# A change to a kernel

A Trainium2 kernel in raw Bass. Each change is traced through the code before it is run; then its result is given, and at the end why.

## The inputs

From the reference program:

~~~python
D_MODEL = 2048
BATCH = 1
SEQ = 256
DEPTH = 1
HEAD_DIM = 128
N_ATTN_HEADS = 8
ATTN_WIDTH = N_ATTN_HEADS * HEAD_DIM
N_CONV_GROUPS = 8
CONV_CH = N_CONV_GROUPS * HEAD_DIM
MIX_WIDTH = ATTN_WIDTH + CONV_CH
IN_COLS = 3 * ATTN_WIDTH + 2 * CONV_CH
CONV_K = 31
MOBA_BLOCK = 256
MOBA_TOPK = 3
Q_CHUNK = 128
D_FF = -(-8 * D_MODEL // (3 * 256)) * 256
N_MOD = 6
RMS_EPS = 1e-6
LN_EPS = 1e-5
NEG_INF = -1e30
CHUNK = 64
N_META = 16
D_ATTN = D_MODEL // 2
ATTN_HEADS = D_ATTN // HEAD_DIM
POOL_WINDOWS = (2, 4, 8, 16)
N_POOL_GROUPS = len(POOL_WINDOWS)
D_POOL = D_MODEL // 2
POOL_GROUP_DIM = D_POOL // N_POOL_GROUPS
D_FF_2 = 11 * D_MODEL // 4
CONV_WIDTH = 3
Q_BLOCK = 128
EPS = 1e-6
SPLIT_SIZES = (D_ATTN, D_ATTN, D_ATTN, ATTN_HEADS, D_POOL, D_MODEL, D_MODEL)
SPLIT_IDX = tuple(int(i) for i in np.cumsum(SPLIT_SIZES)[:-1])
D_IN = sum(SPLIT_SIZES)
F_OFF = 3 * D_ATTN
_drawn_inputs = setup_inputs
def setup_inputs(seed=0):
    out = dict(first_inputs(seed))
    for name, value in second_inputs(seed + 1).items():
        if name != "x":
            out[name + "_2"] = value
    return out
def setup_inputs(seed=0):
    import zlib
    import numpy as np
    out = dict(_drawn_inputs(seed))
    spreads = {}
    factors = {'mix_pre_g': 7.378,
     'mix_post_g': 7.185,
     'conv_b': 4.908,
     'conv_ln_g': 7.377,
     'conv_ln_b': 8.0,
     'ffn_pre_g': 5.957,
     'ffn_post_g': 7.903,
     'mix_pre_g_2': 3.217,
     'mix_post_g_2': 11.642,
     'ffn_pre_g_2': 9.057,
     'ffn_conv_b_2': 21.383,
     'ffn_post_g_2': 65.15}
    for name, (base, spread) in spreads.items():
        noise = np.random.default_rng([zlib.crc32(name.encode()), seed]).standard_normal(out[name].shape)
        drawn = base * np.exp(spread * noise) if base else spread * noise
        out[name] = __import__('jax').numpy.asarray(drawn.astype(out[name].dtype))
    for name, factor in factors.items():
        out[name] = (out[name] * factor).astype(out[name].dtype)
    return out
~~~

## The kernel

This version passes the check below. Parts that the changes do not touch are left out, as marked.

~~~python
import numpy as np
import concourse.bass as bass
from concourse import mybir
from contextlib import ExitStack, contextmanager
D = 2048
KT = D // 128
SEQ, META = 256, 16
ALL = SEQ + META
LIVE0 = META - 2
LIVE = ALL - LIVE0
HD, HEADS = 128, 8
DA = HD * HEADS
AT = DA // 128
CONV_K = 31
F = 5632
FT = F // 128
CHUNK = 512
NCHUNK = F // CHUNK
# ... lines 19 to 21 left out
RING = 4
# ... lines 23 to 28 left out
FFN_HALVES = NCHUNK * 24
HALVES = 112 + FFN_HALVES + 2 + 64 + 96 + 2 + 32 + FFN_HALVES
POOL_X = [kt % 3 != 2 and kt < KT - 1 for kt in range(KT)]
ADA_ROW = [(2, a) for a in range(KT)] + [(3 + r // 3, 3 * b + r % 3) for b in range(4) for r in range(6)] \
    + [(3 + r // 4, 12 + r % 4) for r in range(8)] + [(5, a) for a in range(KT)]
ADA_RING = 4
# ... lines 35 to 41 stand in the diff
        self.c, self.i, self.per, self.c0 = start, None, 0, 0
    def enter(self, i, per):
        self.i, self.per, self.c0 = i, per, self.c
    def leave(self, trips):
        assert self.c - self.c0 == self.per, (self.c - self.c0, self.per)
        self.c, self.i = self.c0 + self.per * trips, None
    def at(self, mult=1, add=0):
        base = self.c * mult + add
        return base if self.i is None or not self.per else self.i * (self.per * mult) + base
    def div(self, d, mult, add):
        base = (self.c // d) * mult + add
        if self.i is None or not self.per:
            return base
        assert self.per % d == 0
        return self.i * (self.per // d * mult) + base
    def mod(self, d):
        assert self.i is None or self.per % d == 0
        return self.c % d
    def next(self, n=1, mult=1, add=0):
        self.c += n
        return self.at(mult, add)
class Banks:
    def __init__(self):
        self.had, self.pair, self.read = [Count(), Count()], 0, None
# ... lines 66 to 70 left out
        b, self.read = self.bank(), self.had[self.pair].at(1, 2)
# ... lines 72 to 80 left out
def loop(eng, trips, *counts):
    flat = []
    for c, per in counts:
        if isinstance(c, Banks):
            flat += [(c.had[0], (per + 1) // 2), (c.had[1], per // 2)]
        else:
            flat.append((c, per))
    counts = flat
    with eng.Fori(0, trips) as i:
        for c, per in counts:
            c.enter(i, per)
        yield i
    for c, _ in counts:
        c.leave(trips)
def ds(start, size=1):
    return bass.ds(start, size)
def build(nc, tokens, params, conv_taps, f_bias, ada_w, w_in, w_out, w_gate, w_up, w_down, w_in_2, w_f_2,
# ... lines 98 to 101 left out
    with ctx:
        base = (nc.sbuf_base + 31) // 32 * 32
        sizes = dict(raw=RING * 4096, hi=RING * 4096, lo=RING * 4096, xt=KT * ALL * 4,
                     hhi=KT * ALL * 4, hlo=KT * ALL * 4, r1=KT * ALL * 4, r2=38400, r3=40960)
        at, region = 0, {}
# ... lines 107 to 119 left out
        def sem(name):
            return ctx.enter_context(nc.semaphore(name))
# ... lines 122 to 131 left out
        y1 = place("y1", "hhi", 0, [128, KT, ALL])
# ... lines 133 to 142 left out
        acc_b = place("acc_b", "r2", 27136, [128, D])
# ... lines 144 to 159 left out
        ada_raw = place("ada_raw", "r3", 0, [128, ADA_RING, D])
        acc = place("acc", "r3", ADA_RING * 8192, [128, D])
# ... lines 162 to 174 left out
        mask = sb("mask", [128, QSUM])
# ... lines 176 to 179 left out
        cact = sb("cact", [128, KT])
# ... lines 181 to 200 left out
        bank_free = [sem(f"bank_free{n}") for n in range(4)]
        c_loaded, rows_loaded = sem("c_loaded"), sem("rows_loaded")
        consts = sem("consts")
        cact_ready = sem("cact_ready")
# ... lines 205 to 214 stand in the diff
        coef_ready = sem("coef_ready")
        sq_ready = sem("sq_ready")
        sq_used = sem("sq_used")
# ... lines 218 to 223 left out
        h_ready = sem("h_ready")
# ... lines 225 to 227 left out
        y_zero = sem("y_zero")
# ... lines 229 to 233 left out
        s_done = sem("s_done")
        v_done = sem("v_done")
        soft = sem("soft")
# ... lines 237 to 260 left out
        def _(sp):
            halves = Count()
            def half(src):
                slot = halves.mod(RING)
                sp.wait_ge(lo_ready, halves.at(1, 1))
                sp.dma_start(raw[:, slot].rearrange("p t n -> p (t n)"), src).then_inc(raw_loaded[slot], 16)
# ... lines 267 to 277 left out
            for part in (1, 0):
                with loop(sp, 4, (pre, 4)) as i:
                    rows = [sp.snap(i * 512 + n * 128) for n in range(4)]
                    for n in range(4):
                        slot = pre.mod(4)
                        sp.wait_ge(pre_used, pre.at(1, 1))
                        sp.dma_start(ada_pre[:, slot], ada_w[ds(rows[n], 128), part * D:(part + 1) * D])\
                          .then_inc(pre_loaded[slot], 16)
# ... lines 286 to 300 left out
            def ffn(gate, up, up0, down):
                for n in range(2):
                    k_tiles(gate, n)
                for n in range(2):
                    k_tiles(up, up0 + n)
                with loop(sp, NCHUNK - 1, (halves, 24)) as i:
                    gates = [sp.snap(i * 2 + 2 + n) for n in range(2)]
                    ups = [sp.snap(i * 2 + up0 + 2 + n) for n in range(2)]
                    chunk = sp.snap(i)
                    for n in gates:
                        k_tiles(gate, n)
                    down_rows(down, chunk)
                    for n in ups:
                        k_tiles(up, n)
                down_rows(down, NCHUNK - 1)
# ... lines 316 to 345 left out
            for j in range(4):
                for kt in range(4 * j, 4 * j + 4):
                    wait_x(sp, kt, 3, x_ready, x_added)
                sp.dma_start(out[:, 4 * j:4 * j + 4, :], xt[:, 4 * j:4 * j + 4, SB]).then_inc(stored, 16)
            sp.wait_ge(stored, 64)
        @block.gpsimd
        def _(gp):
            gp.memset(ident[:, :], 0.0).then_inc(consts, 1)
            gp.memset(ones[:, :], 1.0).then_inc(consts, 1)
            gp.memset(eps[:, 0:1], 1e-6).then_inc(consts, 1)
            gp.memset(eps[:, 1:2], 1e-5).then_inc(consts, 1)
            gp.wait_ge(consts, 4)
            gp.affine_select(out=ident[:, :], in_=ident[:, :], compare_op=ALU.not_equal, fill=1.0,
                             base=0, pattern=[[-1, 128]], channel_multiplier=1).then_inc(consts, 1)
            gp.memset(mask[:, :], 0.0).then_inc(consts, 1)
            gp.wait_ge(consts, 6)
            m = mask[:, 0:512].rearrange("p (j k) -> p j k", j=2)
            gp.affine_select(out=m, in_=m, compare_op=ALU.is_ge, fill=NEG, base=0,
                             pattern=[[128, 2], [-1, SEQ]], channel_multiplier=1).then_inc(consts, 1)
            def ada_load(a):
                slot, (part, kt) = ADA_SLOT[a], ADA_ROW[a]
# ... lines 367 to 373 stand in the diff
                for kt in range(KT):
                    if POOL_X[kt]:
                        gp.wait_ge(y_scaled, n * KT + kt + 1)
                        gp.tensor_tensor(xt[:, kt, cols], xt[:, kt, cols], src[:, kt, cols], ALU.add).then_inc(x_added, 1)
            def sum_squares(before, width):
                for kt in range(KT):
                    gp.wait_ge(sq_ready, before + kt + 1)
                    if kt == 0:
                        gp.tensor_copy(rstd[:, 0:width], sq[:, 0, 0:width]).then_inc(sq_used, 1)
                    else:
                        gp.wait_ge(sq_used, before + kt)
                        gp.tensor_tensor(rstd[:, 0:width], rstd[:, 0:width], sq[:, kt % 2, 0:width], ALU.add)\
                          .then_inc(sq_used, 1)
# ... lines 387 to 414 stand in the diff
            gp.memset(mask[:, :], 0.0).then_inc(consts, 1)
            gp.memset(u2[:, :, 0:META], 0.0).then_inc(pads, 1)
            gp.memset(lf[0][:, 0:256], 0.0).then_inc(pads, 1)
            gp.memset(lf[1][:, 0:256], 0.0).then_inc(pads, 1)
            gp.wait_ge(consts, 8)
            for j in range(3):
                m = mask[0:QT, QO[j]:QO[j] + QW[j]]
                gp.affine_select(out=m, in_=m, compare_op=ALU.is_ge, fill=NEG, base=LIVE0 + QT * j,
                                 pattern=[[-1, QW[j]]], channel_multiplier=1).then_inc(consts, 1)
            gp.tensor_scalar(pick[:, :], ident[0:HEADS, 0:HEADS], -1.0 / SCALE, 0.0, ALU.mult, ALU.add)\
              .then_inc(consts, 1)
            gp.wait_ge(consts, 12)
            with loop(gp, 4) as i:
                gp.wait_ge(s_done, i * 2 + HEADS)
                for o in range(2):
                    gp.tensor_copy(sel[:, o, :], pick[:, ds(i * 2 + o)].to_broadcast([HEADS, QT]))\
# ... lines 431 to 433 left out
            gp.wait_ge(h_ready, 4 * KT)
            gp.memset(y[:, :, SB], 0.0).then_inc(y_zero, 1)
# ... lines 436 to 438 left out
        def _(act):
            halves, done, banks = Count(), Count(RING), Banks()
            def convert():
                if halves.i is None and halves.c >= HALVES:
                    return
                slot = halves.mod(RING)
                act.wait_ge(raw_loaded[slot], halves.div(RING, 16, 16))
                act.wait_ge(half_used, halves.at(1, 1))
                act.activation(w_hi[:, slot], raw[:, slot], ACT.Copy).then_inc(hi_ready, 1)
# ... lines 448 to 466 left out
            act.activation(cact[:, :], ccol, ACT.Silu).then_inc(cact_ready, 1)
            act.wait_ge(rows_loaded, 64)
            sqs, terms = Count(), Count()
            def square(src, cols, kt):
                if sqs.c >= 2:
                    act.wait_ge(sq_used, sqs.at(1, -1))
# ... lines 473 to 482 left out
            def squares_of_sums(src, cols, first, n_halves):
                for o in range(2):
                    act.wait_ge(bank_free[first + o], banks.read)
                    square(src, cols, n_halves + o)
            def root(width, n=D, summed=None):
                if summed is None:
                    act.wait_ge(sq_used, sqs.at())
                else:
                    act.wait_ge(sum_ready, summed)
                act.activation(stat[:, 0:width], bank[:, B_N, 0:width], ACT.Sqrt, scale=1.0 / n,
                               bias=eps[:, 0:1] if n == D else eps[:, 1:2]).then_inc(root_ready, 1)
            def h_tile(kt, cols, shift=None):
                act.wait_ge(term_ready, terms.next())
                if shift is None:
                    act.activation(h_hi[:, kt, cols], y[:, kt, cols], ACT.Copy).then_inc(h_hi_ready, 1)
# ... lines 498 to 503 left out
            cens = Count()
            squares(xt, SB)
            act.wait_ge(consts, 5)
            root(SEQ)
            act.wait_ge(mod_ready, 2)
            for kt in range(KT):
# ... lines 510 to 526 stand in the diff
                        for o in range(2):
                            act.wait_ge(bank_free[2 + o], banks.free())
                            act.activation(sigg[:, o], bank[:, b + o, 0:SEQ], ACT.Sigmoid).then_inc(bank_free[b + o], 1)
                done.next(4)
                banks.close()
            vs, masked, pts, outs = Count(), Count(), Count(), Count()
            def exps(sm, tiles, v_parts):
                act.wait_ge(v_done, vs.next())
                for dst, src in v_parts:
                    act.activation(dst, src, ACT.Copy).then_inc(v_copied, 1)
                act.wait_ge(p_masked, masked.next())
                for rows, o, w, j in tiles:
                    act.activation(sm[0:rows, o:o + w], sm[0:rows, o:o + w], ACT.Exp, bias=mx[0:rows, j:j + 1],
                                   accum_out=rs[0:rows, j:j + 1]).then_inc(p_exp, 1)
            def copy_pt(parts):
                act.wait_ge(pt_done, pts.next())
                for dst, src in parts:
                    act.activation(dst, src, ACT.Copy).then_inc(pt_copied, 1)
            def round_out(a_hi, head, width):
                act.wait_ge(o_done, outs.next())
                act.activation(a_hi[:, ds(head), 0:width], bank[:, B_P:B_P + 1, 0:width], ACT.Copy).then_inc(o_hi, 1)
            def attend(n, pair, sm, exp_tiles, v_parts, pt_parts, a_hi, width):
                if n == 4:
                    copy_pt(pt_parts)
                if n == 5:
                    round_out(a_hi, pair * 2, width)
                    act.wait_ge(v_done, vs.at(1, 1))
                if n in (2, 6):
                    exps(sm, exp_tiles, v_parts)
                if n == 8:
                    copy_pt(pt_parts)
                if n == 9:
                    round_out(a_hi, pair * 2 + 1, width)
# ... lines 560 to 566 stand in the diff
                    if pair is not None:
                        attend1(n, pair)
                    if n in (5, 8, 11):
                        act.wait_ge(half_used, done.next(4))
                        b = banks.close()
# ... lines 572 to 584 stand in the diff
                    attend1(n, 3)
                if n == 8:
                    attend1(9, 3)
                if 1 <= n <= 8:
                    act.wait_ge(half_used, done.next(1))
                    b = banks.close()
# ... lines 591 to 599 stand in the diff
                    root(SEQ, DA)
                    for t in range(AT):
                        act.wait_ge(ln_term, t + 1)
                        act.activation(cv[:, t, :], cv[:, t, :], ACT.Silu, bias=lnb[:, t:t + 1]).then_inc(ln_silu, 1)
                        act.wait_ge(ln_silu, t + 1)
                        act.activation(c_hi[:, t, SB], cv[:, t, :], ACT.Copy).then_inc(mix_hi, 1)
            done.next(8)
            for _ in range(8):
                banks.close()
            for j in range(8):
                convert()
                convert()
                if j:
                    squares_of_sums(y1, SB, b, 2 * j - 2)
# ... lines 614 to 621 left out
            taps, gelus, hids = Count(), Count(), Count()
            def gate1(i, b, t):
                for o in range(2):
                    act.activation(sg[:, t + o], bank[:, b + o, 0:SEQ], ACT.Silu).then_inc(bank_free[b + o], 1)
            def up1(i, b, t):
                for o in range(2):
                    act.wait_ge(bank_free[b + o], banks.read)
                    act.activation(hid_hi[:, t + o], hid[:, t + o], ACT.Copy).then_inc(hid_hi_ready, 1)
            def tap(dst, i, b, t, first):
                for o in range(2):
                    ch = i * 4 + (t + o + first)
                    act.activation(dst[:, t + o:t + o + 1, :], bank[:, b + o:b + o + 1, 0:SEQ], ACT.Identity,
                                   scale=pcol[:, 4, ds(ch)], bias=pcol[:, 3, ds(ch)]).then_inc(tap_ready, 1)
            def gate2(i, b, t):
                tap(sg, i, b, t, 0)
                for o in range(2):
                    act.wait_ge(bank_free[b + o], banks.read)
                    act.activation(sg[:, t + o], sg[:, t + o], ACT.Gelu_apprx_tanh).then_inc(gelu_ready, 1)
            def up2(i, b, t):
                tap(va, i, b, t, FT)
# ... lines 642 to 664 stand in the diff
                    if j:
                        squares_of_sums(y, SB, b, 2 * j - 2)
                    done.next(1)
# ... lines 668 to 674 stand in the diff
            def forget_gates(step):
                if step == 0:
                    act.wait_ge(half_used, done.next(2))
                    act.wait_ge(mod_ready, 6)
# ... lines 679 to 684 left out
                if step == 2:
                    act.activation(sc_in[:, :], sc_in[:, :], ACT.Exp, scale=-1.0).then_inc(f_step, 1)
                if step == 3:
                    act.activation(sc_in[:, :], sc_in[:, :], ACT.Ln, bias=1.0).then_inc(f_step, 1)
            every = slice(0, ALL)
            attend2 = lambda n, pair: attend(
# ... lines 691 to 720 left out
            def gate(dst, bias, tile):
                b = banks.close()
                for o in range(2):
                    act.activation(dst[:, o:o + 1], bank[:, b + o:b + o + 1, 0:LIVE], ACT.Sigmoid,
                                   bias=bias[:, ds(tile + o)]).then_inc(bank_free[b + o], 1)
            for n in range(10):
# ... lines 727 to 731 left out
                if 1 <= n <= 8:
                    act.wait_ge(d_ready, n)
                    act.activation(d_hi[:, n - 1], sq[:, (n - 1) % 2, 0:LIVE], ACT.Copy).then_inc(d_hi_ready, 1)
# ... lines 735 to 739 left out
            for g in range(4):
# ... lines 741 to 744 left out
                for o in range(2):
                    t = 2 * g + o
                    act.wait_ge(d_lo_ready if t < 2 else pl_lo_ready, AT if t < 2 else t - 1)
                    act.activation(sq[:, t % 2, 0:LIVE], bank[:, b + o, 0:LIVE], ACT.Copy, scale=pscale[:, t:t + 1])\
                       .then_inc(bank_free[b + o], 1)
                    act.wait_ge(bank_free[b + o], banks.read)
                    act.activation(pl_hi[:, t], sq[:, t % 2, 0:LIVE], ACT.Copy).then_inc(pl_hi_ready, 1)
            def mix(body):
                skip(2, 1)
                for o in range(2):
                    act.wait_ge(m_ready, ms.next())
                    act.activation(m_hi[:, ds(body * 2 + o)], gp_s[:, o:o + 1], ACT.Copy).then_inc(m_hi_ready, 1)
            with loop(act, 7, (halves, 12), (done, 12), (banks, 4), (ms, 2)) as i:
                mix(i)
                for n in range(2):
# ... lines 760 to 762 left out
                    if n == 1:
                        act.wait_ge(m_lo_ready, ms.at())
# ... lines 765 to 774 left out
            for b in range(4):
                act.wait_ge(bank_free[b], banks.had[b // 2].at(1, 1))
# ... lines 777 to 789 left out
            out_tiles(b, 14)
            squares_of_sums(y2, ST, b, 14)
            root(LIVE, summed=3)
# ... lines 793 to 799 stand in the diff
            def convert():
                if halves.i is None and halves.c >= HALVES:
                    return
                slot = halves.mod(RING)
                dve.wait_ge(hi_ready, halves.at(1, 1))
                dve.tensor_tensor(w_lo[:, slot], raw[:, slot], fp(w_hi[:, slot]), ALU.subtract).then_inc(lo_ready, 1)
                halves.next()
            def group(n=4):
                for _ in range(n):
# ... lines 809 to 811 left out
            def skip(n_halves, n_groups):
                for _ in range(n_halves):
# ... lines 814 to 825 left out
            def clear(dst):
                dve.memset(dst[:, :], 0.0).then_inc(acc_zero, 1)
                dve.wait_ge(acc_zero, zeros.next())
            def finish(part):
                dve.wait_ge(ada_sum, parts_done.next())
                dve.tensor_tensor(mod[:, part], bank[:, B_N, 496:512], adab[:, KT * part:KT * part + KT], ALU.add)\
                   .then_inc(mod_ready, 1)
            def mod_rows(dst, i):
                for n in range(4):
                    dve.wait_ge(pre_loaded[n], pre.div(4, 16, 16))
                    dve.wait_ge(pre_used, pre.at(1, 4))
                    dve.scalar_tensor_tensor(out=dst[:, :], in0=ada_pre[:, n], scalar=cact[:, ds(i * 4 + n)],
                                             in1=dst[:, :], op0=ALU.mult, op1=ALU.add).then_inc(pre_used, 1)
                    pre.next()
            def shift_term(kt):
                dve.scalar_tensor_tensor(out=y[:, ds(kt), SB], in0=xt[:, ds(kt), SB], scalar=coef[:, 0, ds(kt)],
                                         in1=rstd[:, 0:SEQ].rearrange("p (a n) -> p a n", a=1),
                                         op0=ALU.mult, op1=ALU.mult).then_inc(term_ready, 1)
            roots, hs, ys = (Count() for _ in range(3))
            def inverse(width):
                dve.wait_ge(root_ready, roots.at(1, 1))
# ... lines 847 to 852 left out
            def h_rest(kt, cols, shift=None):
                dve.wait_ge(h_hi_ready, hs.next())
                if shift is None:
                    dve.tensor_tensor(h_lo[:, kt, cols], y[:, kt, cols], fp(h_hi[:, kt, cols]), ALU.subtract)\
                       .then_inc(h_ready, 1)
                else:
                    dve.scalar_tensor_tensor(out=h_lo[:, kt, cols], in0=y[:, kt, cols], scalar=shift[:, kt:kt + 1],
                                             in1=fp(h_hi[:, kt, cols]), op0=ALU.add, op1=ALU.subtract)\
                       .then_inc(h_ready, 1)
# ... lines 862 to 868 left out
            def residual(src, cols, scale):
                width = cols.stop - cols.start
                def add(kt):
                    if POOL_X[kt]:
                        return
                    dve.wait_ge(y_scaled, ys.at(1, kt + 1))
                    dve.tensor_tensor(xt[:, kt, cols], xt[:, kt, cols], src[:, kt, cols], ALU.add).then_inc(x_ready, 1)
                for kt in range(KT):
                    dve.scalar_tensor_tensor(out=src[:, kt, cols], in0=src[:, kt, cols], scalar=scale[:, kt:kt + 1],
                                             in1=rstd[:, 0:width], op0=ALU.mult, op1=ALU.mult).then_inc(y_scaled, 1)
                    if kt:
                        add(kt - 1)
                add(KT - 1)
                ys.next(KT)
                n = ys.c // KT
                dve.wait_ge(x_ready, n * (KT - sum(POOL_X)))
                dve.wait_ge(x_added, n * sum(POOL_X))
            dve.wait_ge(cact_ready, 1)
# ... lines 887 to 894 left out
            dve.scalar_tensor_tensor(out=coef[:, 0], in0=mod[:, 1], scalar=1.0, in1=g_mix1,
                                     op0=ALU.add, op1=ALU.mult).then_inc(coef_ready, 1)
# ... lines 897 to 910 left out
            dve.wait_ge(h_ready, KT)
            dve.memset(upad[:, :, 0:CONV_K - 1], 0.0).then_inc(conv_step, 1)
            steps = Count(1)
            def conv(t, first, last):
                def u(j):
                    return upad[:, ds(t), j:j + SEQ]
                w = lambda j: cwt[:, ds(t), j]
                dst = (cv[:, ds(t), :], cvb[:, :].rearrange("p (a n) -> p a n", a=1))
                for j in range(first, last):
                    if j in (0, 1, CONV_K):
                        dve.wait_ge(conv_step, steps.at())
                    else:
                        dve.wait_ge(conv_step, steps.at(1, -1))
                    if j == 0:
                        op = dve.tensor_scalar(dst[0], u(0), w(0), cb[:, ds(t)], ALU.mult, ALU.add)
                    elif j == 1:
                        op = dve.tensor_scalar(dst[1], u(1), w(1), None, ALU.mult)
                    elif j < CONV_K:
                        op = dve.scalar_tensor_tensor(out=dst[j % 2], in0=u(j), scalar=w(j), in1=dst[j % 2],
                                                      op0=ALU.mult, op1=ALU.add)
                    else:
# ... lines 932 to 948 stand in the diff
                a = banks.close()
                for o in range(2):
# ... lines 951 to 972 stand in the diff
            def softmax_max(sm, parts, tiles, rows):
                dve.wait_ge(s_done, scored.next())
                for o, w, src in parts:
                    dve.scalar_tensor_tensor(out=sm[0:rows, o:o + w], in0=src, scalar=SCALE, in1=mask[0:rows, o:o + w],
                                             op0=ALU.mult, op1=ALU.add).then_inc(soft, 1)
                dve.wait_ge(soft, soft_n.next(len(parts)))
                for o, w, j in tiles:
                    dve.reduce_max(mx[0:rows, j:j + 1], sm[0:rows, o:o + w], AX.X).then_inc(soft, 1)
                dve.wait_ge(soft, soft_n.next(len(tiles)))
                n = len(tiles)
                dve.tensor_scalar(mx[0:rows, 0:n], mx[0:rows, 0:n], -1.0, None, ALU.mult).then_inc(p_masked, 1)
            def softmax_norm(sm, tiles, rows):
                n = len(tiles)
                dve.wait_ge(p_exp, exped.next(n))
                dve.reciprocal(rs[0:rows, 0:n], rs[0:rows, 0:n]).then_inc(soft, 1)
                dve.wait_ge(soft, soft_n.next())
                for o, w, j in tiles:
                    dve.tensor_scalar(sm[0:rows, o:o + w], sm[0:rows, o:o + w], rs[0:rows, j:j + 1], None, ALU.mult)\
                       .then_inc(p_ready, 1)
            def out_rest(a_hi, a_lo, head, width):
                dve.wait_ge(o_hi, outs.next())
                dve.tensor_tensor(a_lo[:, ds(head), 0:width], bank[:, B_P:B_P + 1, 0:width],
                                  fp(a_hi[:, ds(head), 0:width]), ALU.subtract).then_inc(o_lo, 1)
            def attend(n, pair, sm, parts, tiles, rows, a_hi, a_lo, width):
                if n in (5, 9):
                    out_rest(a_hi, a_lo, pair * 2 + n // 9, width)
                if n in (1, 5):
                    softmax_max(sm, parts, tiles, rows)
                if n in (3, 7):
# ... lines 1002 to 1008 stand in the diff
                    if pair is not None:
# ... lines 1010 to 1027 stand in the diff
                    dve.tensor_tensor(dst[:, first + o, SB], dst[:, first + o, SB], bank[:, b + o, 0:SEQ], ALU.add)\
                       .then_inc(bank_free[b + o], 1)
            for n in range(16):
                convert()
                if n <= 8:
                    attend1(n, 3)
                if n == 8:
                    attend1(9, 3)
                if n < 8:
# ... lines 1037 to 1043 stand in the diff
                    done.next(8)
                    for _ in range(8):
                        banks.close()
                if n >= 9:
                    dve.wait_ge(half_used, done.next())
                    add_group(y1, 2 * (n - 9))
                if n == 9:
                    dve.wait_ge(mu_sum, 1)
                    dve.tensor_scalar(stat[:, 0:SEQ], bank[:, B_N, 0:SEQ], 1.0 / DA, None, ALU.mult).then_inc(stat_ready, 1)
                    dve.wait_ge(stat_ready, 1)
                    for t in range(AT):
                        dve.tensor_tensor(cv[:, t, :], cv[:, t, :], stat[:, 0:SEQ], ALU.subtract).then_inc(cen_ready, 1)
                if n == 11:
                    inverse(SEQ)
                    for t in range(AT):
                        dve.scalar_tensor_tensor(out=cv[:, t, :], in0=cv[:, t, :], scalar=lng[:, t:t + 1],
                                                 in1=rstd[:, 0:SEQ], op0=ALU.mult, op1=ALU.mult).then_inc(ln_term, 1)
# ... lines 1061 to 1074 left out
            dve.tensor_tensor(coef[:, 1], mod[:, 2], g_mixp1, ALU.mult).then_inc(coef_ready, 1)
            dve.scalar_tensor_tensor(out=coef[:, 2], in0=mod[:, 4], scalar=1.0, in1=g_ffn1,
                                     op0=ALU.add, op1=ALU.mult).then_inc(coef_ready, 1)
# ... lines 1078 to 1082 left out
            hids, taps, nexts, gelus = (Count() for _ in range(4))
            def rest(t):
                for o in range(2):
                    dve.wait_ge(hid_hi_ready, hids.next())
                    dve.tensor_tensor(hid_lo[:, t + o], hid[:, t + o], fp(hid_hi[:, t + o]), ALU.subtract)\
                       .then_inc(hid_lo_ready, 1)
            def down(with_ada, with_mod=False):
                dve.wait_ge(y_zero, 1 if with_ada else 2)
                for j in range(8):
                    if with_mod and j == 2:
                        finish(5)
                        dve.wait_ge(mod_ready, 6)
                        dve.tensor_tensor(coef[:, 3], mod[:, 5], g_ffnp1, ALU.mult).then_inc(coef_ready, 1)
# ... lines 1096 to 1099 left out
            def gate1(i, t):
                skip(4, 1)
            def up1(i, t):
# ... lines 1103 to 1109 left out
            def more_taps(dst, i, b, t, first):
                for k in (1, 2):
                    for o in range(2):
                        if k == 1:
                            dve.wait_ge(tap_ready, taps.next())
                        else:
                            dve.wait_ge(tap_next, nexts.at(1, o + 1))
                        ch = i * 4 + (t + o + first)
                        dve.scalar_tensor_tensor(out=dst[:, t + o:t + o + 1, :], in0=bank[:, b + o:b + o + 1, k:k + SEQ],
                                                 scalar=pcol[:, 4 + k, ds(ch)], in1=dst[:, t + o:t + o + 1, :],
                                                 op0=ALU.mult, op1=ALU.add)\
                           .then_inc(tap_next if k == 1 else bank_free[b + o], 1)
                nexts.next(2)
            def gate2(i, t):
                more_taps(sg, i, group(), t, 0)
            def up2(i, t):
                b = group()
                more_taps(va, i, b, t, FT)
                for o in range(2):
                    dve.wait_ge(bank_free[b + o], banks.read)
                    dve.wait_ge(gelu_ready, gelus.next())
                    dve.tensor_tensor(hid[:, t + o], va[:, t + o], sg[:, t + o], ALU.mult).then_inc(hid_ready, 1)
                rest(t)
            def ffn(gate, up, n_taps, with_ada):
# ... lines 1134 to 1145 stand in the diff
            inverse(SEQ)
            residual(y, SB, coef[:, 3])
            inverse(ALL)
            h_tiles(slice(0, ALL), g_mix2)
# ... lines 1150 to 1154 left out
            for n in range(9):
                dve.wait_ge(scan, n + 1)
                a, b, s = lf[n % 2], lf[(n + 1) % 2], 1 << n
                dve.tensor_tensor(b[:, 256:], a[:, 256:], a[:, 256 - s:256 + ALL - s], ALU.add).then_inc(scan, 1)
# ... lines 1159 to 1167 left out
            dve.wait_ge(consts, 11)
# ... lines 1169 to 1275 left out
        def _(pe):
            halves, banks = Count(), Banks()
            def half(x_hi, x_lo, kts, width, first, last, fixed=None):
                slot = halves.mod(RING)
# ... lines 1280 to 1316 left out
            def ada_total(acc):
# ... lines 1318 to 1320 left out
                mm.then_inc(ada_sum, 1)
            pe.wait_ge(consts, 5)
# ... lines 1323 to 1342 left out
            def turn_p(n_tiles, parts):
                pe.wait_ge(p_ready, probs_n.next(n_tiles))
                for dst, src in parts:
                    rows = src.shape[0]
# ... lines 1347 to 1372 left out
            def heads1(attended):
                banks.pair = 0
                v_ready = banks.had[0].at(1, 1)
                for n in range(12):
                    if attended:
# ... lines 1378 to 1384 stand in the diff
            with loop(pe, 3, (halves, 12), (banks, 3), (probs_n, 4), (ptc, 2), (vtc, 2)):
                heads1(True)
            v_ready = banks.had[0].at(1, 1)
            for n in range(16):
                if n <= 8:
# ... lines 1390 to 1396 stand in the diff
                    pe.wait_ge(conv_step, 1 + AT * (CONV_K + 1))
                    pe.wait_ge(mod_ready, 3)
                    for t in range(AT):
                        mm = pe.matmul(bank[:, B_N, 0:SEQ], ones[:, :], cv[:, t, :], start=t == 0, stop=t == AT - 1)
# ... lines 1401 to 1403 left out
                if n == 10:
                    channel_sums(SEQ, AT)
                if n == 0:
                    pe.wait_ge(o_lo, HEADS // 2)
# ... lines 1408 to 1414 stand in the diff
                for q in range(2):
                    quarter(q, c_hi, c_lo, SB, AT, ready=(mix_ready, 0))
            pe.wait_ge(mod_ready, 5)
            squares_summed(SEQ)
            channel_sums(SEQ)
            downs = Count()
            def ffn(cols, h_base, with_ada):
                def chunk(ready=None):
                    for g in range(2):
                        product(h_hi, h_lo, cols, ready=ready)
                def down():
                    pe.wait_ge(hid_lo_ready, downs.next(4))
                    for j in range(8):
                        half(lambda kt: hid_hi[:, kt], lambda kt: hid_lo[:, kt], range(4), SEQ, True, True)
                chunk((h_ready, h_base))
                chunk()
                with loop(pe, NCHUNK - 1, (halves, 24), (banks, 12), (downs, 4)):
                    chunk()
                    down()
                    chunk()
                pe.wait_ge(hid_lo_ready, downs.next(4))
                for j in range(8):
                    half(lambda kt: hid_hi[:, kt], lambda kt: hid_lo[:, kt], range(4), SEQ, True, True)
                    if j == 0 and with_ada:
                        pe.wait_ge(ada_used, 64)
                        ada_total(acc)
                pe.wait_ge(mod_ready, 6)
                squares_summed(SEQ)
# ... lines 1443 to 1488 left out
            for h in range(2):
                slot = halves.mod(RING)
# ... lines 1491 to 1528 left out
def laid_out(a):
    def part(*vectors):
        cols = columns(*vectors)
# ... lines 1532 to 1536 left out
    cols = np.stack([
        part(a["ada_b"], a["c"], a["pool_scale_2"]),
        part(a["mix_pre_g"], a["mix_post_g"], a["ffn_pre_g"], a["ffn_post_g"],
             a["conv_ln_g"], a["conv_ln_b"], a["conv_b"]),
        part(a["mix_pre_g_2"], a["mix_post_g_2"], a["ffn_pre_g_2"], a["ffn_post_g_2"],
             b_in_2[:f0], b_in_2[u0:]),
# ... lines 1543 to 1567 left out
~~~

## The check

Each version is built for the chip and then run in the instruction-level simulator with its race detector on. The run must end, and the outputs must be finite and agree with the reference within bounds. A version can fail by a data race, a semaphore race, a deadlock, NaN or inf, wrong values, a read of memory that it has not written, or a refusal by the build. The simulator fills memory that was never written with NaN and refuses most reads of bytes that still belong to an earlier tile.

## Change 1, to the kernel above

~~~diff
--- before.py
+++ after.py
@@ -35,7 +35,6 @@
 ADA_SLOT = [a % 4 for a in range(KT)] + [r % 3 for r in range(24)] + [r % 4 for r in range(8)] \
     + [a % 4 if a < KT - (NCHUNK - 1) else 0 for a in range(KT)]
 ADA_TAIL = (0, 1, 3, 4, 6, 7, 9, 10)
-DVE_COL = 1664
 SB, ST = slice(META, ALL), slice(LIVE0, ALL)
 class Count:
     def __init__(self, start=0):
@@ -205,10 +204,7 @@
         pre_loaded = [sem(f"pre_loaded{n}") for n in range(4)]
         pre_used = sem("pre_used")
         ada_loaded = [sem(f"ada_loaded{n}") for n in range(ADA_RING)]
-        ada_scaled = sem("ada_scaled")
         ada_used = sem("ada_used")
-        ada_rest = sem("ada_rest")
-        rest_zero = sem("rest_zero")
         acc_zero = sem("acc_zero")
         ada_sum = sem("ada_sum")
         mod_ready = sem("mod_ready")
@@ -367,7 +363,6 @@
                 before = [b for b in range(a) if ADA_SLOT[b] == slot]
                 if before:
                     gp.wait_ge(ada_used, before[-1] + 1)
-                    gp.wait_ge(ada_rest, min(before[-1] + 1, 3 * KT))
                 gp.dma_start(ada_raw[:, slot], ada_w[128 * kt:128 * kt + 128, part * D:(part + 1) * D])\
                   .then_inc(ada_loaded[slot], 16)
             def residual(src, cols, n):
@@ -387,28 +382,14 @@
             gp.wait_ge(ada_sum, 2)
             for a in range(ADA_RING):
                 ada_load(a)
-            for a in range(4 * KT):
-                part, kt = ADA_ROW[a]
-                cols = slice(0, DVE_COL if part < 5 else D)
-                dst = acc_b if part == 3 else acc
-                if kt == 0:
-                    if part == 4:
-                        gp.wait_ge(ada_sum, 3)
-                    if part == 5:
-                        sum_squares(KT + AT, SEQ)
-                        residual(y1, SB, 0)
-                        gp.wait_ge(h_ready, 2 * KT)
-                        gp.memset(y[:, :, SB], 0.0).then_inc(y_zero, 1)
-                        gp.wait_ge(ada_sum, 5)
-                    gp.memset(dst[:, cols], 0.0).then_inc(acc_zero, 1)
-                    gp.wait_ge(acc_zero, part + 1)
-                gp.wait_ge(ada_scaled, a + 1)
-                if a:
-                    gp.wait_ge(ada_used, a)
-                gp.tensor_tensor(dst[:, cols], dst[:, cols], ada_raw[:, ADA_SLOT[a], cols], ALU.add).then_inc(ada_used, 1)
-                for b in range(ADA_RING, 4 * KT):
-                    if a == max(x for x in range(b) if ADA_SLOT[x] == ADA_SLOT[b]):
-                        ada_load(b)
+            for a in range(ADA_RING, 3 * KT + 4):
+                ada_load(a)
+            sum_squares(KT + AT, SEQ)
+            residual(y1, SB, 0)
+            gp.wait_ge(h_ready, 2 * KT)
+            gp.memset(y[:, :, SB], 0.0).then_inc(y_zero, 1)
+            for a in range(3 * KT + 4, 4 * KT):
+                ada_load(a)
             sum_squares(3 * KT + AT, SEQ)
             residual(y, SB, 1)
             gp.wait_ge(h_ready, 3 * KT)
@@ -510,17 +491,9 @@
                 h_tile(kt, SB, mod[:, 0])
                 if kt % 4 == 3 and kt < 4 * LEAD:
                     convert()
-            slot_loads = [Count() for _ in range(ADA_RING)]
-            act.wait_ge(cact_ready, 1)
-            def ada_row(kt, slot):
-                act.wait_ge(ada_loaded[slot], slot_loads[slot].next(1, 16))
-                act.activation(ada_raw[:, slot], ada_raw[:, slot], ACT.Copy, scale=cact[:, ds(kt)])\
-                   .then_inc(ada_scaled, 1)
-            with loop(act, 4, (halves, 8), (done, 8), (banks, 2), *((c, 1) for c in slot_loads)) as i:
+            with loop(act, 4, (halves, 8), (done, 8), (banks, 2)):
                 for n in range(8):
                     convert()
-                    if n % 2:
-                        ada_row(i * 4 + n // 2, n // 2)
                     if n == 4:
                         act.wait_ge(half_used, done.next(4))
                         b = banks.close()
@@ -560,7 +533,7 @@
             attend1 = lambda n, pair: attend(n, pair, sm1, [(128, 0, SEQ, 0), (128, SEQ, SEQ, 1)],
                                              [(v_t1[:, :, :], quarters(B_V, 2))],
                                              [(p_t1[:, :], bank[:, B_P, 0:384])], a1_hi, SEQ)
-            def heads1(body, pair):
+            def heads1(pair):
                 banks.pair = 0
                 for n in range(12):
                     convert()
@@ -572,13 +545,9 @@
                         for o in range(2):
                             act.activation(qkv1[:, n // 4 + n // 11 - 1, o], bank[:, b + o, 0:SEQ], ACT.Copy)\
                                .then_inc(bank_free[b + o], 1)
-                    if n % 2 == 0:
-                        k = n // 2
-                        ada_row(body * 3 + k if k < 3 else (body + 1) * 3 + (k - 6), k % 3)
-            heads1(0, None)
-            with loop(act, 3, (halves, 12), (done, 12), (banks, 3), (vs, 2), (masked, 2), (pts, 2), (outs, 2),
-                      *((c, 2) for c in slot_loads[:3])) as i:
-                heads1(i + 1, i)
+            heads1(None)
+            with loop(act, 3, (halves, 12), (done, 12), (banks, 3), (vs, 2), (masked, 2), (pts, 2), (outs, 2)) as i:
+                heads1(i)
             for n in range(16):
                 convert()
                 if n <= 8:
@@ -591,9 +560,6 @@
                     for o in range(2):
                         act.activation(y1[:, 2 * n - 2 + o, SB], bank[:, b + o, 0:SEQ], ACT.Copy)\
                            .then_inc(bank_free[b + o], 1)
-                if n in ADA_TAIL:
-                    k = ADA_TAIL.index(n)
-                    ada_row(12 + k % 4, k % 4)
                 if n == 9:
                     squares(cv, slice(0, SEQ), AT, (cen_ready, cens))
                 if n == 11:
@@ -642,23 +608,16 @@
                 for o in range(2):
                     act.wait_ge(hid_ready, hids.next())
                     act.activation(hid_hi[:, t + o], hid[:, t + o], ACT.Copy).then_inc(hid_hi_ready, 1)
-            def ffn(gate, up, n_hids, with_ada, n_sum):
+            def ffn(gate, up, n_hids, n_sum):
                 def chunk(i, read):
                     for g in range(2):
                         read(i, group(), 2 * g)
                 first = (gate, 0), (gate, 2), (up, 0), (up, 2)
-                a = 0
                 for read, t in first:
                     read(0, group(), t)
-                    for n in range(with_ada * (2 - t // 2)):
-                        ada_row(a, ADA_SLOT[3 * KT + a])
-                        a += 1
-                with loop(act, NCHUNK - 1, (halves, 24), (done, 24), (banks, 12), (hids, n_hids),
-                          (slot_loads[0], with_ada)) as i:
+                with loop(act, NCHUNK - 1, (halves, 24), (done, 24), (banks, 12), (hids, n_hids)) as i:
                     chunk(i + 1, gate)
                     skip(8, 8)
-                    if with_ada:
-                        ada_row(i + a, 0)
                     chunk(i + 1, up)
                 for j in range(8):
                     convert()
@@ -668,7 +627,7 @@
                     b = banks.close()
                 squares_of_sums(y, SB, b, 14)
                 root(SEQ, summed=n_sum)
-            ffn(gate1, up1, 0, 1, 2)
+            ffn(gate1, up1, 0, 2)
             squares(xt, slice(0, ALL), update=1)
             root(ALL)
             h_tiles(slice(0, ALL))
@@ -793,7 +752,7 @@
             squares(xt, ST, update=2)
             root(LIVE)
             h_tiles(ST)
-            ffn(gate2, up2, 4, 0, 4)
+            ffn(gate2, up2, 4, 4)
         @block.vector
         def _(dve):
             halves, done, banks = Count(), Count(RING), Banks()
@@ -932,17 +891,27 @@
                         op = dve.tensor_tensor(dst[0], dst[0], dst[1], ALU.add)
                     op.then_inc(conv_step, 1)
                     steps.next()
+            rows, slot_loads = Count(), [Count() for _ in range(ADA_RING)]
+            def ada_row(dst, slot, kt, first=False):
+                dve.wait_ge(ada_loaded[slot], slot_loads[slot].next(1, 16))
+                if first:
+                    op = dve.tensor_scalar(dst[:, :], ada_raw[:, slot], cact[:, kt:kt + 1], None, ALU.mult)
+                else:
+                    dve.wait_ge(ada_used, rows.at())
+                    op = dve.scalar_tensor_tensor(out=dst[:, :], in0=ada_raw[:, slot], scalar=cact[:, ds(kt)],
+                                                  in1=dst[:, :], op0=ALU.mult, op1=ALU.add)
+                op.then_inc(ada_used, 1)
+                rows.next()
             def gated(body, tile):
                 if tile is not None:
                     for o in range(2):
                         dve.wait_ge(bank_free[2 + o], banks.had[1].at(1, 1))
                 for n in range(8):
                     convert()
-                    if n in (2, 4, 6):
-                        rest_row(acc, n // 2 - 1)
+                    if n % 2:
+                        ada_row(acc, n // 2, body * 4 + n // 2, tile is None and n == 1)
                     if tile is not None:
                         conv(tile, 4 * n, 4 * n + 4)
-                rest_row(acc, 3)
                 dve.wait_ge(half_used, done.next(8))
                 g = banks.close()
                 g_read = banks.read
@@ -951,22 +920,10 @@
                     dve.wait_ge(bank_free[g + o], g_read)
                     dve.tensor_tensor(upad[:, ds(body * 2 + o), CONV_K - 1:], bank[:, a + o:a + o + 1, 0:SEQ],
                                       sigg[:, o:o + 1], ALU.mult).then_inc(bank_free[a + o], 1)
-            rests, rest_zeros = Count(), Count()
-            def clear_rest(dst):
-                dve.memset(dst[:, DVE_COL:], 0.0).then_inc(rest_zero, 1)
-                dve.wait_ge(rest_zero, rest_zeros.next())
-            def rest_row(dst, slot):
-                dve.wait_ge(ada_scaled, rests.at(1, 1))
-                if rests.c:
-                    dve.wait_ge(ada_rest, rests.at())
-                dve.tensor_tensor(dst[:, DVE_COL:], dst[:, DVE_COL:], ada_raw[:, slot, DVE_COL:], ALU.add)\
-                   .then_inc(ada_rest, 1)
-                rests.next()
-            clear_rest(acc)
             gated(0, None)
-            with loop(dve, 3, (halves, 8), (done, 8), (banks, 2), (steps, CONV_K + 1), (rests, 4)) as i:
+            with loop(dve, 3, (halves, 8), (done, 8), (banks, 2), (steps, CONV_K + 1), (rows, 4),
+                      *((c, 1) for c in slot_loads)) as i:
                 gated(i + 1, i)
-            clear_rest(acc_b)
             for o in range(2):
                 dve.wait_ge(bank_free[2 + o], banks.had[1].at(1, 1))
             scored, soft_n, exped, outs = (Count() for _ in range(4))
@@ -1002,7 +959,7 @@
                     softmax_norm(sm, tiles, rows)
             attend1 = lambda n, pair: attend(n, pair, sm1, [(0, 512, bank[:, B_S, :])], [(0, SEQ, 0), (SEQ, SEQ, 1)],
                                              128, a1_hi, a1_lo, SEQ)
-            def heads1(pair, tile):
+            def heads1(body, pair, tile):
                 banks.pair = 0
                 for n in range(12):
                     convert()
@@ -1010,18 +967,18 @@
                         attend1(n, pair)
                     if n == 6 and pair is None:
                         finish(2)
-                        clear_rest(acc)
                     if n % 2:
                         k = n // 2
-                        rest_row(acc if k >= 3 else acc_b, k % 3)
+                        ada_row(acc if k >= 3 else acc_b, k % 3, body * 3 + k % 3, pair is None and k % 3 == 0)
                     conv(tile, min(3 * n, 2 * n + 8), min(3 * n + 3, 2 * n + 10))
                 done.next(12)
                 for _ in range(3):
                     banks.close()
-            heads1(None, 3)
+            heads1(0, None, 3)
+            dve.wait_ge(consts, 7)
             with loop(dve, 3, (halves, 12), (done, 12), (banks, 3), (steps, CONV_K + 1), (scored, 2), (soft_n, 8),
-                      (exped, 4), (outs, 2), (rests, 6)) as i:
-                heads1(i, i + 4)
+                      (exped, 4), (outs, 2), (rows, 6), *((c, 2) for c in slot_loads[:3])) as i:
+                heads1(i + 1, i, i + 4)
             def add_group(dst, first):
                 b = banks.close()
                 for o in range(2):
@@ -1037,7 +994,7 @@
                     conv(AT - 1, 4 * n, 4 * n + 4)
                 if n - 1 in ADA_TAIL:
                     k = ADA_TAIL.index(n - 1)
-                    rest_row(acc if k >= 4 else acc_b, k % 4)
+                    ada_row(acc if k >= 4 else acc_b, k % 4, 12 + k % 4)
                 if n == 14:
                     finish(3)
                 if n == 8:
@@ -1134,12 +1091,18 @@
                 def chunk(i, read):
                     for g in range(2):
                         read(i, 2 * g)
-                chunk(0, gate)
-                chunk(0, up)
+                a = 0
+                for read, t in (gate, 0), (gate, 2), (up, 0), (up, 2):
+                    read(0, t)
+                    for n in range(with_ada * (2 - t // 2)):
+                        ada_row(acc, ADA_SLOT[3 * KT + a], a, a == 0)
+                        a += 1
                 with loop(dve, NCHUNK - 1, (halves, 24), (done, 24), (banks, 12), (hids, 4), (taps, 2 * n_taps),
-                          (nexts, 2 * n_taps), (gelus, n_taps)) as i:
+                          (nexts, 2 * n_taps), (gelus, n_taps), (rows, with_ada), (slot_loads[0], with_ada)) as i:
                     chunk(i + 1, gate)
                     down(with_ada)
+                    if with_ada:
+                        ada_row(acc, 0, i + a)
                     chunk(i + 1, up)
                 down(with_ada, bool(with_ada))
             ffn(gate1, up1, 0, 1)
@@ -1378,7 +1341,6 @@
                         attend1(n, v_ready)
                     elif n == 5:
                         pe.wait_ge(ada_used, 16)
-                        pe.wait_ge(ada_rest, 16)
                         ada_total(acc)
                     quarter(n % 4, h_hi, h_lo, SB)
             heads1(False)
@@ -1390,7 +1352,6 @@
                     attend1(n, v_ready)
                 if n == 13:
                     pe.wait_ge(ada_used, 44)
-                    pe.wait_ge(ada_rest, 44)
                     pe.wait_ge(ln_term, 1)
                     ada_total(acc_b)
                 if n == 8:
@@ -1408,7 +1369,6 @@
                 half(lambda kt: a1_hi[:, kt, :], lambda kt: a1_lo[:, kt, :],
                      range(n // 8 * 4, n // 8 * 4 + 4), SEQ, True, True)
             pe.wait_ge(ada_used, 48)
-            pe.wait_ge(ada_rest, 48)
             pe.wait_ge(mod_ready, 4)
             ada_total(acc)
             for j in range(8):
~~~

### Trace

1. The diff in order.
 - Constants: `DVE_COL` goes.
 - Semaphores: `ada_scaled`, `ada_rest` and `rest_zero` go.
 - Pool: `ada_load` loses its `ada_rest` wait. The accumulation loop goes; loads, `sum_squares`, `residual` and the `y_zero` memset stay.
 - ScalarE: `ada_row` and its calls in the gated loop, `heads1`, the tail and `ffn` go.
 - VectorE: a new `ada_row(dst, slot, kt, first)` takes whole rows of `ada_raw` into `acc` or `acc_b`, with counters `rows` and `slot_loads`. It is called in `gated`, `heads1`, the tail and `ffn`. `clear_rest` and `rest_row` go, and `dve.wait_ge(consts, 7)` is new.
 - TensorE: three `ada_rest` waits go.

2. Legality of the new operands. `dve.tensor_scalar(dst[:, :], ada_raw[:, slot], cact[:, kt:kt+1], None, ALU.mult)` and the `scalar_tensor_tensor` form read [128, 2048] SBUF operands and a [128, 1] scalar. `mod_rows` already uses the second shape with `cact[:, ds(i * 4 + n)]`. `first=True` comes only with integer `kt` 0: body 0, slot 0 in `gated`; body 0, k 0 and 3 in `heads1`; a 0 in `ffn`. Thus the slice `kt:kt+1` never takes a loop expression. The tiles span 128 partitions, so the two inputs share a start quadrant. `cact` is covered by the earlier `dve.wait_ge(cact_ready, 1)`.

3. Is the accumulator started without a clear? Row 0 (part 2) overwrites `acc`. Rows 16 and 19 overwrite `acc_b` (part 3) and `acc` (part 4). Row 48 overwrites `acc` (part 5). Every part begins with a full-width product, so the removed memsets leave no unwritten column. The Pool increments of `acc_zero` go too; the remaining VectorE `clear` waits on its own `zeros.next()`, and its increment is its own.

4. Row numbers against `ADA_ROW`. `gated` body b does kt 4b..4b+3, rows 0 to 15, slots 0..3. `heads1` body b does acc_b kt 3b..3b+2, then acc kt 3b..3b+2, on slots 0,1,2,0,1,2: rows 16..39, matching `3 + r // 3`. The tail at n = 1,2,4,5,7,8,10,11 gives rows 40..47: four for `acc_b`, four for `acc`, kt 12..15. In `ffn`, `with_ada * (2 - t // 2)` gives 2+1+2+1 = 6 rows on slots 0,1,2,3,0,1, and the ten trips give kt 6..15 on slot 0. The total is 64.

5. Counter arithmetic. After body 0 `rows` is 4; trip i=0 waits 4,5,6,7 and trip 2 waits up to 15, with `(rows, 4)`. In `heads1`, body 0 makes rows 22 and trip 2 ends at 40, with `(rows, 6)`. The tail ends at 48, the first ffn part at 54, and the loop with per 1 at 64. Slots 0..2 count 4, then 12 after `heads1`, then 14; slot 3 counts 4, then 6. In `ffn`, slot 0 goes to 15 and 16, then 26. Trip 0 waits 17*16. In the second ffn `with_ada` is 0, so per is 0 and the leave assertion sees no change.

6. Does same-engine accumulation race? The Trainium skill, on the Vector engine, says the DRAIN does not make a same-engine read-after-write safe, so a semaphore is needed. `dve.wait_ge(ada_used, rows.at())` before row r demands r completed rows, and only VectorE now increments `ada_used`. That is the wait. A `first` row skips it, but it does not read `dst`.

7. Can a `first` row overwrite data still being read? Row 0: its load follows Pool's `gp.wait_ge(ada_sum, 2)`, after the sums of parts 0 and 1. Row 16 writes `acc_b`, whose earlier contents were summed by the same point. Row 19 is at n = 7, after `finish(2)` at n = 6, which waits for TensorE's third total; TensorE starts that at `ada_used` 16. Row 48 follows the part 4 total: `coef[:, 2]` is built from `mod[:, 4]` before `ffn`, although the `finish(4)` line itself is left out. These orders close.

8. Totals on TensorE. Rows 0..15 are met by `ada_used` 16. For part 3 the last `acc_b` row is 43, so 44 suffices, while rows 44..47 touch only `acc`. Part 4 needs 48, part 5 needs 64. With a single incrementing engine whose rows run through a chained wait, value v means rows below v are complete. No other increment can meet those waits.

9. Slot reuse. Before load a, Pool waits `ada_used` for the last earlier row of the slot plus one. Load 43 (slot 3) follows row 15; load 40 (slot 0) follows row 37 with wait 38; load 51 follows row 47 with wait 48; load 54 follows row 52 with wait 53. ScalarE's in-place scaling is gone, so VectorE is the only reader. Each slot has its own semaphore and one DMA outstanding, which the DMA page of the Trainium skill calls for.

10. Does the serial Pool order deadlock? Loads through 51 require `ada_used` no higher than 48, reached at VectorE n = 11 in the tail. Pool then runs `sum_squares(KT + AT, SEQ)`, fed by ScalarE squares of y1, which come later. VectorE's first ffn rows 48..51 need loads already issued. Row 52 needs load 52, issued after `h_ready` 2*KT and the `y` memset; the h tiles come before `ffn` on VectorE. `down` waits `y_zero` 1, from the same memset. Load 54 waits 53, already possible before the first loop row. No cycle appears.

11. Orders lost with the removed waits. VectorE used to follow ScalarE and, through it, Pool at each `ada_scaled`. The mask, read in `softmax_max`, is written by Pool with `consts` reaching 7; the added `dve.wait_ge(consts, 7)` stands before the first loop with attention, since `heads1(0, None, 3)` has none. `sm1`, `mx` and `rs` keep `s_done`, `p_exp` and `p_masked`. `sigg` is read after `dve.wait_ge(bank_free[g + o], g_read)`.

12. Is `rstd` safe when Pool no longer waits row by row? Pool's write follows `sq_ready` KT + AT + 1, from ScalarE's y1 square. ScalarE waited for every `ln_term` at n = 11, so VectorE's reads of `rstd` there are complete. `y` is cleared only after `h_ready` 2*KT. For ScalarE, the lost `ada_loaded` wait is covered at the start by `act.wait_ge(mod_ready, 2)`. The aliases inside `r2` and `r3` are mostly left out, so later reuse cannot be followed fully; TensorE reads the last `acc` before `finish(5)`, and VectorE's h tiles follow that.

13. Weighing. Rows, slots, semaphore values and starts all agree, and arithmetic remains fp32 sums of the same products. The riskiest new access is row 19's overwrite of `acc`, closed by `finish(2)` at n = 6; next is the mask read, closed by the new `consts` wait. A hidden alias that relied on a dropped wait remains possible but is not shown. The forecast is that the version passes.

Verdict before the run: it passes the check (chance of passing: 82 in 100).

### Result

The version passed the check. It also gave the right result on a Trainium2 chip.

## Why change 1 passed

A near version failed with a data race:

~~~text
RaceCondition: Single-core race (core 0)
READ(mask) without proper synchronization with prior op WRITE(mask) which is Pool instruction #12, but this READ is only synchronized with Pool instructions through #11.
Prior Instruction I-1369 :  PL TensorScalarAffineSelect out=[dt.float32@mask_set:[[656, 128], [1, 512]]] in=[R[Pool_val_-246811958_1370], dt.float32@mask_set:[[656, 128], [1, 512]]] base=0 pattern=[[128, 2], [-1, 256]] channel_multiplier=1 compare_op=AluOpType.is_ge fill_value=nan  update:S[consts]++1
[cut]
~~~

From that version to this one:

~~~diff
--- before.py
+++ after.py
@@ -976,4 +976,5 @@
                     banks.close()
             heads1(0, None, 3)
+            dve.wait_ge(consts, 7)
             with loop(dve, 3, (halves, 12), (done, 12), (banks, 3), (steps, CONV_K + 1), (scored, 2), (soft_n, 8),
                       (exped, 4), (outs, 2), (rows, 6), *((c, 2) for c in slot_loads[:3])) as i:
~~~

The easiest place to break was `softmax_max`, whose VectorE instruction reads `in1=mask[0:rows, o:o + w]`. Pool writes that mask with the `[[128, 2], [-1, SEQ]]` affine select, which raises `consts` to 7.

Before the change no such wait was needed. Pool itself incremented `ada_used` by its accumulating adds, which come after the mask write in its stream. TensorE waited `pe.wait_ge(ada_used, 16)`, then `ada_total(acc)` raised `ada_sum`, and VectorE's `finish(2)` waited on that before any attention. Now VectorE is the only engine that increments `ada_used`, so the path no longer shows a Pool instruction complete. Loads that Pool issues and VectorE sees through `ada_loaded` show that the transfers finished and that Pool had passed the waits before them, but not that the mask's select, issued earlier on Pool, had completed.

The near version lacks only `dve.wait_ge(consts, 7)`. Its message names the write, I-1369, the `mask_set` affine select with pattern `[[128, 2], [-1, 256]]`, and says the read is synchronized only through Pool #11, one short of #12. The message is cut before the reader; it is likely the first `softmax_max`. The line stands after `heads1(0, None, 3)`, which has no attention, and before the loop that does. The rule comes from the message: a read must be ordered after the completed write.

The trace in hindsight. The forecast was right. Step 11 decided it: it noticed that the mask order left with the removed waits and closed it with `consts` 7. It credited the old order to `ada_scaled` and did not name the `ada_used`, `ada_sum`, `finish(2)` path. Recounting confirms 64 rows, 26 loads on slot 0, `rows` 22 and 40 around `heads1`, and the reuse waits 38, 48 and 53. Step 7's row 48 and step 12's aliases rested on left-out lines, and step 12's `mod_ready` cover for ScalarE was a guess; the pass settles these for the simulator, and the chip gave the right result in its run.

To carry over. When work moves from one engine to another and a semaphore changes its incrementing engine, list every buffer that the old chain of waits also ordered, such as a constant mask written by the old engine, and find a wait that covers its write, direct or through a chain of waits, before the first read.
